# A change to a kernel

A Trainium2 kernel in Tile. Each change is traced through the code before it is run; then its result is given, and at the end why.

## The inputs

From the reference program:

~~~python
D_MODEL = 1024
BATCH = 1
SEQ = 512
DEPTH = 2
CTX_LEN = 256
GRID_W = 64
N_MIXERS = 3
N_MOD = 9
MACARON_WEIGHT = 0.5
D_FF = 256 * ((8 * D_MODEL // 3 + 255) // 256)
NORM_EPS = 1e-6
ROPE_THETA = 10000.0
Q_BLOCK = 128
DA_HEAD_DIM = 64
DA_HEADS = D_MODEL // (2 * DA_HEAD_DIM)
DA_WIDTH = DA_HEADS * 2 * DA_HEAD_DIM
HG_KEY = 128
HG_VAL = 128
HG_HEADS = D_MODEL // HG_VAL
HG_KW = HG_HEADS * HG_KEY
HG_VW = HG_HEADS * HG_VAL
HG_CHUNK = 64
GQA_HEAD_DIM = 128
GQA_Q_HEADS = D_MODEL // GQA_HEAD_DIM
GQA_KV_HEADS = GQA_Q_HEADS // 4
GQA_GROUP = GQA_Q_HEADS // GQA_KV_HEADS
GQA_Q_W = GQA_Q_HEADS * GQA_HEAD_DIM
GQA_KV_W = GQA_KV_HEADS * GQA_HEAD_DIM
N_DA = (DEPTH + N_MIXERS - 1) // N_MIXERS
N_HG = (DEPTH + N_MIXERS - 2) // N_MIXERS
N_GQA = (DEPTH + N_MIXERS - 3) // N_MIXERS
kernel_name = "hybrid_interleaved_dit_block"
_drawn_inputs = setup_inputs
def setup_inputs(seed: int = 0) -> dict:
    key = jax.random.key(seed)
    ks = jax.random.split(key, 24)
    def nrm(k, shape, scale):
        return scale * jax.random.normal(k, shape, jnp.float32)
    def gain(k, shape):
        return 1.0 + 0.02 * jax.random.normal(k, shape, jnp.float32)
    return {
        "x": nrm(ks[0], (BATCH, SEQ, D_MODEL), 1.0),
        "c": nrm(ks[1], (BATCH, D_MODEL), 1.0),
        "ctx": nrm(ks[2], (BATCH, CTX_LEN, D_MODEL), 1.0),
        "c_ctx": nrm(ks[3], (D_MODEL,), 1.0),
        "w_mod": nrm(ks[4], (DEPTH, D_MODEL, N_MOD * D_MODEL), 0.5 * D_MODEL ** -0.5),
        "b_mod": nrm(ks[5], (DEPTH, N_MOD * D_MODEL), 0.01),
        "norm_g": gain(ks[6], (DEPTH, 6, D_MODEL)),
        "ffn_w_in": nrm(ks[7], (DEPTH, 2, D_MODEL, 2 * D_FF), D_MODEL ** -0.5),
        "ffn_w_out": nrm(ks[8], (DEPTH, 2, D_FF, D_MODEL), D_FF ** -0.5),
        "da_w_qkv": nrm(ks[9], (N_DA, D_MODEL, 3 * DA_WIDTH), D_MODEL ** -0.5),
        "da_lambda": nrm(ks[10], (N_DA, 4, DA_HEAD_DIM), 0.1),
        "da_subln": gain(ks[11], (N_DA, 2 * DA_HEAD_DIM)),
        "da_w_o": nrm(ks[12], (N_DA, DA_WIDTH, D_MODEL), DA_WIDTH ** -0.5),
        "hg_w_in": nrm(ks[13], (N_HG, D_MODEL, 3 * HG_KW + 2 * HG_VW), D_MODEL ** -0.5),
        "hg_lower_bound": nrm(ks[14], (2, DEPTH, HG_KW), 0.5),
        "hg_norm": gain(ks[15], (N_HG, HG_VAL)),
        "hg_w_o": nrm(ks[16], (N_HG, HG_VW, D_MODEL), HG_VW ** -0.5),
        "gqa_w_qkv": nrm(ks[17], (N_GQA, D_MODEL, GQA_Q_W + 2 * GQA_KV_W), D_MODEL ** -0.5),
        "gqa_q_norm": gain(ks[18], (N_GQA, GQA_HEAD_DIM)),
        "gqa_k_norm": gain(ks[19], (N_GQA, GQA_HEAD_DIM)),
        "gqa_w_o": nrm(ks[20], (N_GQA, GQA_Q_W, D_MODEL), GQA_Q_W ** -0.5),
    }
def setup_inputs(seed=0):
    import zlib
    import numpy as np
    out = dict(_drawn_inputs(seed))
    spreads = {}
    factors = {'norm_g': 3.425, 'da_subln': 7.79, 'hg_lower_bound': 5.276, 'hg_norm': 8.0}
    for name, (base, spread) in spreads.items():
        noise = np.random.default_rng([zlib.crc32(name.encode()), seed]).standard_normal(out[name].shape)
        drawn = base * np.exp(spread * noise) if base else spread * noise
        out[name] = jnp.asarray(drawn.astype(out[name].dtype))
    for name, factor in factors.items():
        out[name] = (out[name] * factor).astype(out[name].dtype)
    return out
~~~

## The kernel

This version passes the check below. Parts that the changes do not touch are left out, as marked.

~~~python
import bisect
import math
from contextlib import ExitStack
import concourse.bass as bass
import concourse.tile as tile
from concourse import mybir
from concourse._compat import with_exitstack
F32 = mybir.dt.float32
F32R = mybir.dt.float32r
U32 = mybir.dt.uint32
AF = mybir.ActivationFunctionType
ALU = mybir.AluOpType
AX = mybir.AxisListType
PSUM = bass.MemoryType.PSUM
DRAM = bass.MemoryType.DRAM
P = 128
D = 1024
KC = D // P
NLAT = 512
NCTX = 256
NTOK = NLAT + NCTX
LT = NLAT // P
CT = NCTX // P
NT = LT + CT
DFF = 2816
FC = DFF // P
EPS = 1e-6
HEADS = 8
NPAIR = HEADS // 2
LAM_INIT = 0.8 - 0.6 * math.exp(-0.3 * 0)
GROUPS = [(0, 1), (1, 3), (4, 3), (7, 3), (10, 3), (13, 3), (16, 3), (19, 3)]
# ... lines 32 to 57 left out
):
    nc = tc.nc
    ctx.enter_context(tc.manual_schedule())
    def pool(name, bufs=1, space=None, side=None):
        kw = {}
        if space is not None:
            kw["space"] = space
        if side is not None:
            kw["side"] = side
        return tc.tile_pool(name=name, bufs=bufs, reuse_waits="tile", **kw)
    dram = ctx.enter_context(tc.tile_pool(name="dram", bufs=1, space=DRAM))
# ... lines 69 to 71 left out
    sm = ctx.enter_context(pool("sm", 4))
    cur = {}
    def tmp(shape, dtype=F32):
        return cur["tmp"].tile(shape, dtype, tag="tmp", name="tmp")
# ... lines 76 to 78 left out
    def ps_mm(shape):
        return mmp.tile(shape, F32, tag="mm", name="mm")
    def ps_tp(shape):
        return tpp.tile(shape, F32, tag="tp", name="tp")
    def ps_gv(shape):
        return gvp.tile(shape, F32, tag="gv", name="gv")
    x_d = dram.tile([NT, P, D], F32, name="x_d")
    gg_d = [dram.tile([2, D], F32, name=f"gg_d{i}") for i in range(6)]
    on_d = [[dram.tile([P, NTOK], F32, name=f"on_d{l}_{h}") for h in range(HEADS)] for l in range(2)]
    st_d = {
        (p, w): dram.tile([2, 2, 4, 32, NTOK], F32, name=f"st_d{p}{w}") for p in range(NPAIR) for w in "qk"
    }
    ident = per.tile([P, P], F32, name="ident")
    ones = per.tile([P, 1], F32, name="ones")
    epsc = per.tile([P, 1], F32, name="epsc")
    halfc = per.tile([P, 1], F32, name="halfc")
    cs = per.tile([P, KC, 32], F32, name="cs")
    bm = per.tile([P, 2, 9, KC], F32, name="bm")
    ng = per.tile([P, 2, 6, KC], F32, name="ng")
    modF = per.tile([P, 2, 9, KC, 2], F32, name="modF")
    Af = per.tile([P, 6, KC, 2], F32, name="Af")
    GGf = per.tile([P, 6, 2, KC], F32, name="GGf")
    craw = sm.tile([P, KC, 2], F32, name="craw", bufs=1)
# ... lines 102 to 107 left out
    class Jobs:
        def __init__(self):
            self.jobs = []
            self.pos = {}
            self.loaded = 0
            self.done = 0
            self.raws = {}
            self.res = {}
            self.limit = 0
            self.load_limit = 1 << 30
            self.gates = {}
            self.open = {True}
            self.units = []
        def add(self, key, src, shape, use, gate=None, unit=False):
            self.pos[key] = len(self.jobs)
            if gate is not None:
                self.gates[len(self.jobs)] = gate
            if unit:
                self.units.append(len(self.jobs))
            self.jobs.append((key, src, shape, use))
        def load_to(self, n):
            while self.loaded < min(n, len(self.jobs), self.load_limit):
                key, src, shape, _ = self.jobs[self.loaded]
                r = rawp.tile(shape, F32, tag="raw", name="raw")
                nc.sync.dma_start(out=r, in_=src)
                self.raws[self.loaded] = r
                self.loaded += 1
        def upto(self, n):
            n = min(n, self.limit, len(self.jobs))
            while self.done < n and self.gates.get(self.done, True) in self.open:
                self.load_to(self.done + 1)
                key, _, _, use = self.jobs[self.done]
                self.res[key] = use(self.raws.pop(self.done))
                self.done += 1
                self.load_to(self.done + 3)
        def look(self, key, ahead):
            j = bisect.bisect_right(self.units, self.pos[key]) + ahead - 1
            self.upto(self.units[min(j, len(self.units) - 1)] + 1)
        def need(self, key, ahead=0):
            self.upto(self.pos[key] + 1)
            if ahead:
                self.look(key, ahead)
            return self.res.pop(key)
    J = Jobs()
    def split(dst_hi, dst_lo, src):
        nc.scalar.copy(out=dst_hi, in_=src)
        nc.vector.tensor_tensor(out=dst_lo, in0=src, in1=dst_hi.bitcast(F32), op=ALU.subtract)
    def conv_unit(raw):
        n = raw.shape
        hl = hlp.tile([P, 2] + list(n[1:]), F32R, tag="hl", name="hl")
        split(hl[:, 0], hl[:, 1], raw)
        return hl
    def conv_wo(raw):
        hl = cur["wo"].tile([P, 2, D], F32R, tag="wo", name="wo")
        split(hl[:, 0], hl[:, 1], raw)
        return hl
    def conv_on(l, h):
        def use(raw):
            n = NTOK if l == 0 else NLAT
            o = cur["oT"][:, h] if h < 6 else cur["fp"].tile([P, 2, NTOK], F32R, tag="a", name="oa", bufs=3)
            split(o[:, 0, :n], o[:, 1, :n], raw)
            return o
        return use
    class Mods:
        def __init__(self):
            self.steps = iter(())
            self.left = 0
            self.pend = []
            self.loaded = []
        def start(self, parts, rings):
            self.parts = list(parts)
            self.todo = [(l, part, k) for (l, part) in parts for k in range(KC)]
            self.rings = rings
            self.ri = 0
            self.loaded = []
            self.left = len(parts) * (KC + 3)
            self.steps = self.run()
            for _ in rings:
                self.load()
        def load(self):
            if self.todo:
                l, part, k = self.todo.pop(0)
                pl, tag = self.rings[self.ri % len(self.rings)]
                self.ri += 1
                r = pl.tile([P, D], F32, tag=tag, name="mw", bufs={"mr": 2, "a": 3, "wo": 3}[tag])
                nc.sync.dma_start(out=r, in_=w_mod[l, k * P:(k + 1) * P, part * D:(part + 1) * D])
                self.loaded.append(r)
        def run(self):
            for (l, part) in self.parts:
# ... lines 197 to 232 left out
                if kind == 2:
                    nc.tensor.transpose(g[0:16, 0:128], GGf[:, si].rearrange("p m c -> p (m c)"), ident)
                    gt = sm.tile([16, P], F32, tag="gt", name="gt", bufs=1)
                    nc.vector.tensor_copy(gt, g[0:16, 0:128])
                    nc.gpsimd.dma_start(out=gg_d[si].rearrange("m (c p) -> (m c) p", p=P), in_=gt)
                yield
        def step(self, n=1):
            for _ in range(n):
                if self.left:
                    next(self.steps, None)
                    self.left -= 1
        def pace(self, slots):
            self.step(-(-self.left // max(slots, 1)))
    M = Mods()
    def load_gg(si):
        g = []
        for m in range(2):
            g.append(cur["mr"].tile([P, D], F32, tag="mr", name="gg"))
            nc.gpsimd.dma_start(out=g[m], in_=gg_d[si][m:m + 1, :].to_broadcast([P, D]))
        return g
    def rstd_of(src, n=1024.0):
        junk = tmp([P, D])
        ms = sm.tile([P, 1], F32, tag="ms", name="ms")
        nc.scalar.activation(out=junk, in_=src, func=AF.Square, scale=1.0 / math.sqrt(n), accum_out=ms)
        r = sm.tile([P, 1], F32, tag="rs", name="rs")
        nc.gpsimd.tensor_tensor(out=r, in0=ms, in1=epsc, op=ALU.add)
        nc.gpsimd.tensor_tensor(out=r, in0=r, in1=halfc, op=ALU.pow)
        return r
    class Ticker:
        def __init__(self):
            self.gen = None
            self.acc = 0.0
            self.every = 1.0
        def __call__(self, cost):
            self.acc += cost
            while self.acc >= self.every:
                self.acc -= self.every
                if self.gen is not None:
                    next(self.gen, None)
        def finish(self):
            if self.gen is not None:
                for _ in self.gen:
                    pass
            self.gen = None
    class Events:
        def __init__(self, events):
            self.events = sorted(events, key=lambda e: e[0])
            self.n = 0
        def __call__(self, cost=None):
            self.n += 1
            while self.events and (cost is None or self.events[0][0] <= self.n):
                self.events.pop(0)[1]()
    class Boundary:
        def __init__(self, si, y, xt, gg, nxt, nt, last=False, spill=False):
            self.si, self.y, self.xt, self.gg, self.nxt, self.nt = si, y, xt, gg, nxt, nt
            self.last, self.spill = last, spill
            self.r = {}
            self.r2 = {}
            self.hT = None
            self.units = 0
            self.rest = {}
        def stage_a(self, t):
            self.r[t] = rstd_of(self.y[:, t])
        def stage_b(self, t):
            y = self.y
            nc.vector.scalar_tensor_tensor(
                out=y[:, t], in0=y[:, t], scalar=self.r[t], in1=self.gg[0 if t < LT else 1], op0=ALU.mult, op1=ALU.mult)
            eng = nc.vector if t == self.nt - 1 else nc.gpsimd
            eng.tensor_tensor(out=self.xt[:, t], in0=self.xt[:, t], in1=y[:, t], op=ALU.add)
        def stage_n(self, t):
            xt = self.xt
            if self.last:
                nc.sync.dma_start(out=out[t * P:(t + 1) * P, :], in_=xt[:, t])
                return
            self.r2[t] = rstd_of(xt[:, t])
            if self.spill:
                nc.scalar.dma_start(out=x_d[t], in_=xt[:, t])
        def stage_c(self, t):
            if not self.last:
                nc.scalar.activation(out=self.y[:, t], in_=self.xt[:, t], func=AF.Copy, scale=self.r2[t])
# ... lines 313 to 367 left out
        def stream(self, mm):
            self.advance(2)
            self.flush(-1)
            for j in range(2 * self.nt):
                self.advance(j + 3)
                mm(j // 4, (2 * (j % 4), 2 * (j % 4) + 1))
                self.flush(j)
        def flush(self, j):
            for f, t in self.rest.get(j, ()):
                f(t)
    def new_hT():
        return per.tile([P, KC, 2, NTOK], F32R, tag="hT", name="hT")
    PASSES = ((0, 0), (0, 1), (1, 0))
    def mm_k(ps_ap, w, mv, k, nk=KC):
        for i, (a, b) in enumerate(PASSES):
            nc.tensor.matmul(
                out=ps_ap, lhsT=w[a], rhs=mv[b],
                start=(k == 0 and i == 0), stop=(k == nk - 1 and i == 2))
    def proj(w, hT, pt, a, b, tick=None):
        for k in range(KC):
            mm_k(pt, (w[:, 0, k], w[:, 1, k]), (hT[:, k, 0, a:b], hT[:, k, 1, a:b]), k)
            if tick:
                tick(3 * (b - a) / 2400.0)
    limits = {}
    def unit_src(ap, k=KC):
        return ap.rearrange("p (k f) -> p k f", k=k)
    def add_ffn(l, i):
        for c in range(FC):
            for gu in range(2):
                J.add(("w", l, i, c, gu), unit_src(w_in[l, i, c, gu]), [P, KC, P], conv_unit, unit=True)
            J.add(("wo", l, i, c), w_out[l, i, c * P:(c + 1) * P, :], [P, D], conv_wo,
                  gate=(l, i, [c0 for c0, n in GROUPS if c0 <= c < c0 + n][0]))
        limits["ffn", l, i] = len(J.jobs) + 3
# ... lines 401 to 407 left out
    def add_o(l, tag, wsrc):
        for h in range(HEADS):
            if h == 6:
                limits[tag + "o"] = len(J.jobs)
            n = NTOK if l == 0 else NLAT
            J.add((tag + "on", h), on_d[l][h][:, :n], [P, n], conv_on(l, h))
            J.add((tag + "wo", h), wsrc[h * P:(h + 1) * P, :], [P, D], conv_unit if h < 6 else conv_wo, unit=h < 6)
# ... lines 415 to 428 left out
    add_ffn(1, 1)
    def out_tile(t, aT, wos, y, firstg, tick=None, small=False):
        n = len(aT)
        po = None if small else ps_mm([P, D])
# ... lines 433 to 452 left out
    def ffn(l, i, fp, xt, B0, nt, nxt, mods, last=False, spill=False):
# ... lines 454 to 459 left out
        slots = 2 * FC - 8
        J.open.add((l, i, 0))
        for gi, (c0, gn) in enumerate(GROUPS):
            aT = []
            wos = []
            for c in range(c0, c0 + gn):
# ... lines 466 to 471 left out
                    def part(w, ps, b, ks):
                        sl = slice(256 * b, 256 * b + 256)
                        for k in ks:
                            mm_k(ps[:, sl], (w[:, 0, k], w[:, 1, k]), (B0.hT[:, k, 0, sl], B0.hT[:, k, 1, sl]), k)
                    late = []
                    def mm(b, ks):
                        part(wg, pg, b, ks)
                        if late:
                            part(wu, pu, *late.pop())
                        late.append((b, ks))
                        if b == 1 and ks[0] == 0 and mods:
                            M.start(mods, [(cur["mr"], "mr")] * 2)
                        if b == nt // 2 - 1 and ks[0] == 4:
                            J.look(("w", l, i, c, 1), 1)
# ... lines 486 to 515 left out
                a = fp.tile([P, 2, NTOK], F32R, tag="a", name="a", bufs=3)
# ... lines 517 to 524 left out
        B = Boundary(si, y, xt, gg, nxt, nt, last, spill)
        B.tail(lambda t, T: out_tile(t, aT, wos, y, False, T))
        return B
    def open_ffn(st, i):
        cur["tmp"] = st.enter_context(pool(f"tmp{i}", 3))
        cur["mr"] = st.enter_context(pool(f"mr{i}", 2))
        cur["wo"] = st.enter_context(pool(f"wo{i}", 3))
        cur["fp"] = st.enter_context(pool(f"ffn{i}"))
        return cur["fp"]
    def y_tile():
        return cur["y"].tile([P, NT, D], F32, tag="y", name="y")
    with ExitStack() as st:
# ... lines 537 to 539 left out
        xt = fp.tile([P, NT, D], F32, tag="x", name="xt")
        B0 = Boundary(None, y0, xt, None, 0, NT)
        def load_x(t):
            src = x[t * P:(t + 1) * P, :] if t < LT else xc[(t - LT) * P:(t - LT + 1) * P, :]
            nc.sync.dma_start(out=xt[:, t], in_=src)
# ... lines 545 to 558 left out
        N_, C_ = B0.stage_n, B0.stage_c
        B0.rest = {2: [(N_, 4), (N_, 5)], 3: [(C_, 4), (C_, 5)]}
        B = ffn(0, 0, fp, xt, B0, NT, 1, [(0, q) for q in range(2, 8)], spill=True)
        first = (ps_mm([P, D]), ps_mm([P, D]))
        wu = [J.need(("dqk", 0, 0, ab)) for ab in range(2)]
        def part(ab, b, ks):
            sl = slice(256 * b, 256 * b + 256)
            for k in ks:
                mm_k(first[ab][:, sl], (wu[ab][:, 0, k], wu[ab][:, 1, k]), (B.hT[:, k, 0, sl], B.hT[:, k, 1, sl]), k)
        late = []
        def mm_first(b, ks):
            part(0, b, ks)
            if late:
                part(1, *late.pop())
            late.append((b, ks))
# ... lines 574 to 576 left out
    def o_groups(tag, groups, ykey, nt, tick):
        y = cur[ykey]
        for gi, hs in enumerate(groups):
            aT = []
            wos = []
            for h in hs:
                aT.append(J.need((tag + "on", h)))
                tick(1.0)
                wos.append(J.need((tag + "wo", h)))
                tick(1.0)
            for t in range(nt):
                out_tile(t, aT, wos, y, gi == 0, tick, True)
    lamN = per.tile([P, 1], F32, name="lamN")
    sub8 = per.tile([P, 1], F32, name="sub8")
    lbv = per.tile([P, 2, HEADS], F32, name="lbv")
    oml = per.tile([P, 2, HEADS], F32, name="oml")
    hgn = per.tile([P, 1], F32, name="hgn")
    y_st = ExitStack()
    with ExitStack() as st:
        dp = st.enter_context(pool("da"))
        pst = ExitStack()
        pp = pst.enter_context(pool("dproj"))
        J.limit = limits["da"]
        J.load_limit = limits["do"]
        CSt = pp.tile([P, 2, NLAT], F32, name="CSt")
        nc.sync.dma_start(out=CSt, in_=rope_cs)
        lp = pp.tile([P, 4, 64], F32, tag="rt", name="lp", bufs=3)
        nc.sync.dma_start(out=lp, in_=da_lam.to_broadcast([P, 256]).rearrange("p (a b) -> p a b", a=4))
        nc.sync.dma_start(out=sub8, in_=da_sub)
        nc.sync.dma_start(out=hgn, in_=hg_ng)
        lb = pp.tile([P, 2, 2, HEADS], F32, tag="rt", name="lb", bufs=3)
        nc.sync.dma_start(out=lb, in_=hg_lb)
        lq = sm.tile([P, 2, 64], F32, tag="gt", name="lq", bufs=1)
        lv = lp.rearrange("p (a two) b -> p a two b", two=2)
        nc.vector.tensor_tensor(out=lq, in0=lv[:, :, 0], in1=lv[:, :, 1], op=ALU.mult)
        ls = sm.tile([P, 2], F32, tag="ls", name="ls", bufs=1)
        nc.vector.reduce_sum(out=ls, in_=lq, axis=AX.X)
        le = sm.tile([P, 2], F32, tag="le", name="le", bufs=1)
# ... lines 615 to 618 left out
        lm = sm.tile([P, 2, HEADS], F32, tag="lm", name="lm", bufs=1)
# ... lines 620 to 624 left out
        nc.vector.reciprocal(out=lm, in_=lm)
        for dd in range(2):
            nc.vector.tensor_tensor(out=lb[:, :, dd], in0=lb[:, :, dd], in1=lm, op=ALU.mult)
        nc.vector.tensor_tensor(out=lbv, in0=lb[:, :, 0], in1=lb[:, :, 1], op=ALU.add)
        nc.vector.tensor_tensor(out=lbv, in0=lbv, in1=lb[:, :, 0], op=ALU.subtract)
        nc.vector.tensor_scalar(out=oml, in0=lbv, scalar1=-1.0, scalar2=1.0, op0=ALU.mult, op1=ALU.add)
        stk = {}
        def load_stack(p, j):
            kst = dp.tile([P, NTOK], F32R, tag="kst", name="kst", bufs=3)
            qst = dp.tile([P, 2, NTOK], F32R, tag="qst", name="qst", bufs=3)
            nc.sync.dma_start(out=kst.bitcast(F32), in_=st_d[p, "k"][:, :, j].rearrange("v a i t -> (v a) i t"))
            for v in range(2):
                for dup in range(2):
                    nc.sync.dma_start(out=qst[64 * dup:64 * dup + 64, v].bitcast(F32), in_=st_d[p, "q"][v, :, j])
            stk[p, j] = (kst, qst)
        def attn(p, vh):
            items = [(hh, t) for hh in range(2) for t in range(NT)]
            state = {}
            aTs = {}
            def scores_softmax(hh, t):
                n = NTOK if t < LT else NCTX
                pts = []
                sums = sm.tile([P, 2], F32, tag="sums", name="sums")
                for m in range(2):
                    kst, qst = stk[p, 2 * hh + m]
                    sc = ps_mm([P, D])
                    for v in range(2):
                        lhs = qst[:, v, t * P:(t + 1) * P]
                        if t < LT:
                            nc.tensor.matmul(out=sc[:, 0:NLAT], lhsT=lhs, rhs=kst[:, 0:NLAT], start=(v == 0), stop=(v == 1))
                        nc.tensor.matmul(out=sc[:, n - NCTX:n], lhsT=lhs, rhs=kst[:, NLAT:NTOK], start=(v == 0), stop=(v == 1))
                    mx = sm.tile([P, 1], F32, tag="mx", name="mx")
                    nc.vector.reduce_max(out=mx, in_=sc[:, :n], axis=AX.X)
                    nm = sm.tile([P, 1], F32, tag="nm", name="nm")
                    nc.vector.tensor_scalar(out=nm, in0=mx, scalar1=-0.125, scalar2=None, op0=ALU.mult)
                    pt = dp.tile([P, NTOK], F32, tag="pt", name="pt", bufs=4)
                    nc.scalar.activation(out=pt[:, :n], in_=sc[:, :n], func=AF.Exp, scale=0.125, bias=nm,
                                         accum_out=sums[:, m:m + 1])
                    pts.append(pt)
                state[hh, t] = (pts, sums, n)
            def combine(hh, t):
                pts, sums, n = state[hh, t]
                rc = sm.tile([P, 2], F32, tag="rc", name="rc")
                nc.vector.reciprocal(out=rc, in_=sums)
                c1 = sm.tile([P, 1], F32, tag="c1", name="c1")
                nc.vector.tensor_tensor(out=c1, in0=rc[:, 1:2], in1=lamN, op=ALU.mult)
                nc.vector.tensor_scalar(out=pts[0][:, :n], in0=pts[0][:, :n], scalar1=rc[:, 0:1], scalar2=None, op0=ALU.mult)
                nc.vector.scalar_tensor_tensor(
                    out=pts[0][:, :n], in0=pts[1][:, :n], scalar=c1, in1=pts[0][:, :n], op0=ALU.mult, op1=ALU.add)
            def transp(hh, t):
                pts, _, n = state.pop((hh, t))
                nk = n // P
                if t % 2 == 0:
                    aTs[hh, t // 2] = dp.tile([P, NT, 2, 256], F32R, tag="aT", name="aT", bufs=2)
                aT = aTs[hh, t // 2]
                c = (t % 2) * P
                step = 3 if nk == NT else 2
                for k0 in range(0, nk, step):
                    tp = ps_tp([P, step, P])
                    for kk in range(step):
                        nc.tensor.transpose(tp[:, kk], pts[0][:, (k0 + kk) * P:(k0 + kk + 1) * P], ident)
                    split(aT[:, k0:k0 + step, 0, c:c + P], aT[:, k0:k0 + step, 1, c:c + P], tp)
            ofs = {}
            def av(hh, b):
                aT = aTs.pop((hh, b))
                ot = ps_gv([P, 512])
                ks = list(range(NT)) if b < 2 else [LT, LT + 1]
                for n_, kk in enumerate(ks):
                    for i_, (u, v) in enumerate(PASSES):
                        nc.tensor.matmul(
                            out=ot[:, 0:256], lhsT=vh[hh][:, kk, u], rhs=aT[:, n_, v],
                            start=(n_ == 0 and i_ == 0), stop=(n_ == len(ks) - 1 and i_ == 2))
                if b == 0:
                    ofs[hh] = dp.tile([P, NTOK], F32, tag="of", name="of", bufs=2)
                nc.scalar.copy(out=ofs[hh][:, b * 256:b * 256 + 256], in_=ot[:, 0:256])
            def finish(hh):
                of = ofs.pop(hh)
                r = sm.tile([P, NT], F32, tag="r2", name="r2", bufs=2)
                for (j0, j1) in ((0, LT), (LT, NT)):
                    sq = dp.tile([P, NLAT], F32, tag="sq", name="sq", bufs=1)
                    nc.scalar.activation(out=sq[:, 0:(j1 - j0) * P], in_=of[:, j0 * P:j1 * P], func=AF.Square)
                    yield
                    ot = ps_gv([P, 512])
                    for j in range(j1 - j0):
                        nc.tensor.matmul(out=ot[:, j:j + 1], lhsT=sq[:, j * P:(j + 1) * P], rhs=ones, start=True, stop=True)
                    nc.vector.tensor_scalar(out=r[:, j0:j1], in0=ot[:, 0:j1 - j0], scalar1=1.0 / P, scalar2=EPS,
                                            op0=ALU.mult, op1=ALU.add)
                nc.gpsimd.tensor_tensor(out=r, in0=r, in1=halfc.to_broadcast([P, NT]), op=ALU.pow)
                yield
                for (j0, j1) in ((0, LT), (LT, NT)):
                    ot = ps_gv([P, 512])
                    for j in range(j0, j1):
                        nc.tensor.matmul(out=ot[:, (j - j0) * P:(j - j0 + 1) * P], lhsT=r[:, j:j + 1].to_broadcast([P, P]),
                                         rhs=ident, start=True, stop=True)
                    nc.vector.scalar_tensor_tensor(
                        out=of[:, j0 * P:j1 * P], in0=of[:, j0 * P:j1 * P], scalar=sub8, in1=ot[:, 0:(j1 - j0) * P],
                        op0=ALU.mult, op1=ALU.mult)
                    yield
                nc.sync.dma_start(out=on_d[0][2 * p + hh], in_=of)
# ... lines 724 to 726 left out
            def work():
                if fin and next(fin[0], 1) == 1:
                    fin.pop(0)
            for idx in range(n + 2):
                if 1 <= idx <= n:
                    combine(*items[idx - 1])
                if idx >= 2:
                    h1, t1 = items[idx - 2]
                    transp(h1, t1)
                if idx < n:
                    hh, t = items[idx]
                    scores_softmax(hh, t)
                    if t == NT - 1 and hh == 0:
                        load_stack(p, 3)
                yield
                if avs:
                    h2, b2 = avs.pop()
                    av(h2, b2)
                    if b2 == 2:
                        fin.append(finish(h2))
                else:
                    work()
                if idx >= 2 and t1 % 2 == 1:
                    avs.append((h1, t1 // 2))
                yield
            h2, b2 = avs.pop()
            av(h2, b2)
            fin.append(finish(h2))
# ... lines 755 to 757 left out
        T = Ticker()
        for p in range(NPAIR):
            T.every = 47.0 / 33
            for wi, w in enumerate("qk"):
                ab_t = pp.tile([P, 2, NTOK], F32, tag="ab", name="ab_t")
                for ab in range(2):
                    if p == 0 and wi == 0:
                        nc.scalar.copy(out=ab_t[:, ab], in_=first[ab][:, 0:NTOK])
                        continue
                    u = J.need(("dqk", p, wi, ab), 2)
                    for (a0, a1) in ((0, NLAT), (NLAT, NTOK)):
                        pl = ps_tp([P, 512])
                        proj(u, hT, pl[:, 0:a1 - a0], a0, a1, T)
                        nc.scalar.copy(out=ab_t[:, ab, a0:a1], in_=pl[:, 0:a1 - a0])
                hl = pp.tile([P, 2, 2, NTOK], F32R, tag="qkhl", name="qkhl")
                for ab in range(2):
                    t1 = pp.tile([P, NLAT], F32, tag="rt", name="t1", bufs=3)
                    t2 = pp.tile([P, NLAT], F32, tag="rt", name="t2", bufs=3)
                    nc.gpsimd.tensor_tensor(out=t2, in0=ab_t[:, 1, 0:NLAT], in1=CSt[:, 1 - ab], op=ALU.mult)
                    nc.vector.tensor_tensor(out=t1, in0=ab_t[:, 0, 0:NLAT], in1=CSt[:, ab], op=ALU.mult)
                    nc.vector.tensor_tensor(out=t1, in0=t1, in1=t2, op=ALU.subtract if ab == 0 else ALU.add)
                    split(hl[:, 0, ab, 0:NLAT], hl[:, 1, ab, 0:NLAT], t1)
                split(hl[:, 0, :, NLAT:], hl[:, 1, :, NLAT:], ab_t[:, :, NLAT:])
                for v in range(2):
                    for ab in range(2):
                        nc.sync.dma_start(out=st_d[p, w][v, ab].rearrange("j i t -> (j i) t"),
                                            in_=hl[:, v, ab].bitcast(F32))
            vh = [dp.tile([P, NT, 2, P], F32R, tag="vh", name="vh", bufs=3) for _ in range(2)]
            wv = [J.need(("dv", p, 0), 1), J.need(("dv", p, 1), 1)]
            for t2_ in range(NT // 2):
# ... lines 788 to 796 left out
                for hh in range(2):
                    sl = slice(2 * t2_, 2 * t2_ + 2)
                    split(vh[hh][:, sl, 0], vh[hh][:, sl, 1], pv[:, :, hh * P:(hh + 1) * P])
            T.finish()
            for j in range(3):
                load_stack(p, j)
# ... lines 803 to 809 left out
        T.every = 50.0 / 34
        o_groups("d", [(0, 1, 2), (3, 4, 5)], "yo", NT, T)
        T.finish()
    def mixer_tail(l, tag, si, nt, nxt, fp, xp):
        for t in range(nt):
            nc.gpsimd.dma_start(out=xp[:, t], in_=x_d[t])
        gg = load_gg(si)
        J.load_limit = 1 << 30
        J.limit = limits[("da", "hg")[l] + "o2"]
        aT = [J.need((tag + "on", h)) for h in (6, 7)]
        wos = [J.need((tag + "wo", h)) for h in (6, 7)]
        B = Boundary(si, cur["yo"], xp, gg, nxt, nt)
        J.upto(J.limit)
        B.tail(lambda t, T: out_tile(t, aT, wos, cur["yo"], False, T))
        return B
    with ExitStack() as st:
        fp = open_ffn(st, 1)
        xp = fp.tile([P, NT, D], F32, tag="x", name="xp")
        B = mixer_tail(0, "d", 1, NT, 2, fp, xp)
        J.limit = limits["ffn", 0, 1]
        B = ffn(0, 1, fp, xp, B, NT, 3, [(0, 8)] + [(1, q) for q in range(0, 3)])
        J.limit = limits["ffn", 1, 0]
        B = ffn(1, 0, fp, xp, B, NT, 4, [(1, q) for q in range(3, 9)], spill=True)
        vfirst = (ps_mm([P, 4, 256]), ps_mm([P, 4, 256]))
        wv = [J.need(("hi", 0, 0)), J.need(("hi", 0, 1))]
        def part(j, b, ks):
            t = 2 * b + j
            for k in ks:
                mm_k(vfirst[j][:, b], (B.hT[:, k, 0, t * P:(t + 1) * P], B.hT[:, k, 1, t * P:(t + 1) * P]),
                     (wv[k // 4][:, 0, k % 4], wv[k // 4][:, 1, k % 4]), k)
# ... lines 840 to 844 left out
    with ExitStack() as st:
# ... lines 846 to 848 left out
        mk = hp.tile([P, 7, P], U32, name="mk")
        nc.sync.dma_start(out=mk, in_=lmask)
        def blk(ap, L):
            return ap.rearrange("p (n two l) -> p n two l", two=2, l=L)
        def scan(h, F, Kt, qv, gs, v2):
            hh = h % 2
            Qt = hp.tile([P, 2, NLAT], F32, tag="Qt", name="Qt", bufs=1)
            kd = hp.tile([P, NLAT], F32, tag="kd", name="kd", bufs=1)
# ... lines 857 to 859 left out
            att = hp.tile([P, NT, NLAT], F32, tag="att", name="att", bufs=1)
            diag = att.rearrange("p s t -> p (s t)")[:, 0:LT * (NLAT + P)].rearrange("p (i w) -> p i w", i=LT)[:, :, 0:P]
            packs = {}
            def pack(lev):
                L = 1 << (lev - 1)
                Kp = hp.tile([P, NLAT], F32, tag="Kp", name="Kp", bufs=2)
                Qp = hp.tile([P, NLAT], F32, tag="Qp", name="Qp", bufs=2)
                for d in range(2):
                    nc.scalar.copy(out=blk(Kp, L)[:, :, d], in_=blk(Kt[:, d, 0:NLAT], L)[:, :, d])
                    nc.scalar.copy(out=blk(Qp, L)[:, :, 1 - d], in_=blk(Qt[:, d], L)[:, :, 1 - d])
                packs[lev] = (Kp, Qp)
# ... lines 871 to 877 left out
            T = F
            for lev in range(1, 11):
                L = 1 << (lev - 1)
# ... lines 881 to 909 left out
                if lev < 10:
# ... lines 911 to 922 left out
                    if lev <= 8:
                        nb = NTOK // (2 * L)
                        Tn = hp.tile([P, 2, nb], F32, tag=f"T{lev % 2}", name="Tn", bufs=1)
                        Tv = T.rearrange("p d (n two) -> p d n two", two=2)
                        nc.vector.tensor_tensor(out=Tn, in0=Tv[:, :, :, 0], in1=Tv[:, :, :, 1], op=ALU.mult)
                        T = Tn
# ... lines 929 to 935 left out
            of = hp.tile([P, NLAT], F32, tag="of", name="of", bufs=1)
            nc.scalar.copy(out=of, in_=ot)
            sq = hp.tile([P, NLAT], F32, tag="sq", name="sq", bufs=1)
# ... lines 939 to 943 left out
            r = sm.tile([P, LT], F32, tag="r4", name="r4")
# ... lines 945 to 955 left out
        T = Ticker()
        v2 = None
        for h in range(HEADS):
            T.every = (33.0 + (15 if h % 2 == 0 else 0)) / 16
            if h % 2 == 0:
                v2n = hp.tile([P, NT, 256], F32, tag="v2", name="v2", bufs=2)
# ... lines 962 to 977 left out
            F = hp.tile([P, 2, NTOK], F32, tag="F", name="F", bufs=2)
            Kt = hp.tile([P, 2, NTOK], F32, tag="Kt", name="Kt", bufs=2)
            qv = hp.tile([P, NLAT], F32, tag="qv", name="qv", bufs=2)
            gs = hp.tile([P, NLAT], F32, tag="gs", name="gs", bufs=2)
# ... lines 982 to 1006 left out
        T.every = 2.0
        o_groups("h", [(0, 1, 2), (3, 4, 5)], "yo", LT, T)
        T.finish()
    with ExitStack() as st:
        fp = open_ffn(st, 2)
        xp = fp.tile([P, NT, D], F32, tag="x", name="xp")
        B = mixer_tail(1, "h", 4, LT, 5, fp, xp)
        J.limit = limits["ffn", 1, 1]
        ffn(1, 1, fp, xp, B, LT, None, [], last=True)
    y_st.close()
def _layout(inputs):
# ... lines 1018 to 1045 left out
    col = np.tile(np.arange(64, dtype=np.float32), NLAT // 64)
    ang = np.concatenate([r[:, None] * inv, col[:, None] * inv], axis=-1).astype(np.float32)
    co = np.tile(np.cos(ang.astype(np.float64)).astype(np.float32).T, (4, 1))
    si = np.tile(np.sin(ang.astype(np.float64)).astype(np.float32).T, (4, 1))
# ... lines 1050 to 1055 left out
        axis=1)
    return {k: np.ascontiguousarray(v) for k, v in a.items()}
_INS = ["x", "xc", "cT", "w_mod", "bmT", "ngT", "w_in", "w_out", "da_qk", "da_v", "da_lam", "da_sub", "da_wo",
        "hg_w", "hg_i", "hg_lb", "hg_ng", "hg_wo", "rope_cs", "eye", "lmask"]
def kernel(**inputs):
# ... lines 1061 to 1068 left out
    for name in _INS:
        arr = lay[name]
        arrays[f"in_{name}_dram"] = arr
        args.append(nc.dram_tensor(f"in_{name}_dram", arr.shape, _mybir.dt.from_np(arr.dtype), kind="ExternalInput").ap())
    o = nc.dram_tensor("out_0_dram", (NLAT, D), _mybir.dt.from_np(_np.dtype("float32")), kind="ExternalOutput").ap()
# ... lines 1074 to 1078 left out
~~~

## The check

Each version is built for the chip and then run in the instruction-level simulator with its race detector on. The run must end, and the outputs must be finite and agree with the reference within bounds. A version can fail by a data race, a semaphore race, a deadlock, NaN or inf, wrong values, a read of memory that it has not written, or a refusal by the build. The simulator fills memory that was never written with NaN and refuses most reads of bytes that still belong to an earlier tile. Tile gives a tile its slot at its first write; tiles of one tag take their slots in the order in which the code first writes them, while other ready work may be reordered; a deadlock over slots is found when the kernel is built.

## Change 1, to the kernel above

~~~diff
--- before.py
+++ after.py
@@ -263,13 +263,22 @@
             self.gen = None
             self.acc = 0.0
             self.every = 1.0
+            self.now = 0.0
+            self.due = []
+        def later(self, delay, fn):
+            self.due.append((self.now + delay, fn))
         def __call__(self, cost):
+            self.now += cost
+            while self.due and self.due[0][0] <= self.now:
+                self.due.pop(0)[1]()
             self.acc += cost
             while self.acc >= self.every:
                 self.acc -= self.every
                 if self.gen is not None:
                     next(self.gen, None)
         def finish(self):
+            while self.due:
+                self.due.pop(0)[1]()
             if self.gen is not None:
                 for _ in self.gen:
                     pass
@@ -600,11 +609,11 @@
         J.load_limit = limits["do"]
         CSt = pp.tile([P, 2, NLAT], F32, name="CSt")
         nc.sync.dma_start(out=CSt, in_=rope_cs)
-        lp = pp.tile([P, 4, 64], F32, tag="rt", name="lp", bufs=3)
+        lp = pp.tile([P, 4, 64], F32, tag="rt", name="lp", bufs=2)
         nc.sync.dma_start(out=lp, in_=da_lam.to_broadcast([P, 256]).rearrange("p (a b) -> p a b", a=4))
         nc.sync.dma_start(out=sub8, in_=da_sub)
         nc.sync.dma_start(out=hgn, in_=hg_ng)
-        lb = pp.tile([P, 2, 2, HEADS], F32, tag="rt", name="lb", bufs=3)
+        lb = pp.tile([P, 2, 2, HEADS], F32, tag="rt", name="lb", bufs=2)
         nc.sync.dma_start(out=lb, in_=hg_lb)
         lq = sm.tile([P, 2, 64], F32, tag="gt", name="lq", bufs=1)
         lv = lp.rearrange("p (a two) b -> p a two b", two=2)
@@ -629,46 +638,60 @@
         nc.vector.tensor_tensor(out=lbv, in0=lbv, in1=lb[:, :, 0], op=ALU.subtract)
         nc.vector.tensor_scalar(out=oml, in0=lbv, scalar1=-1.0, scalar2=1.0, op0=ALU.mult, op1=ALU.add)
         stk = {}
-        def load_stack(p, j):
-            kst = dp.tile([P, NTOK], F32R, tag="kst", name="kst", bufs=3)
-            qst = dp.tile([P, 2, NTOK], F32R, tag="qst", name="qst", bufs=3)
-            nc.sync.dma_start(out=kst.bitcast(F32), in_=st_d[p, "k"][:, :, j].rearrange("v a i t -> (v a) i t"))
+        def load_stack(p, hh):
+            st_ = dp.tile([P, 5, NTOK], F32R, tag="stk", name="stk", bufs=2)
+            q, k = st_d[p, "q"], st_d[p, "k"]
+            def ld(p0, n, c, src):
+                nc.sync.dma_start(out=st_[p0:p0 + n, c].bitcast(F32), in_=src)
+            j = 2 * hh
+            ld(0, 128, 0, q[:, :, j].rearrange("v a i t -> (v a) i t"))
+            for m in range(2):
+                for dup in range(2):
+                    ld(64 * dup, 64, 2 + m, k[0, :, j + m])
+                ld(64 * m, 64, 4, k[1, :, j + m])
             for v in range(2):
-                for dup in range(2):
-                    nc.sync.dma_start(out=qst[64 * dup:64 * dup + 64, v].bitcast(F32), in_=st_d[p, "q"][v, :, j])
-            stk[p, j] = (kst, qst)
+                ld(64 - 64 * v, 64, 1, q[v, :, j + 1])
+            stk[p, hh] = st_
         def attn(p, vh):
             items = [(hh, t) for hh in range(2) for t in range(NT)]
             state = {}
             aTs = {}
-            def scores_softmax(hh, t):
+            s0s = {}
+            def scores_softmax(hh, t, between):
                 n = NTOK if t < LT else NCTX
+                st_ = stk[p, hh]
+                if t == 0:
+                    s0s[hh] = sm.tile([P, NT], F32, tag="s0", name="s0", bufs=3)
+                s1 = sm.tile([P, 1], F32, tag="s1", name="s1")
+                nms, scs = [], []
+                for m in range(2):
+                    sc = ps_mm([P, D])
+                    r0 = 64 * m
+                    for i in range(2):
+                        lhs = st_[:, m, t * P:(t + 1) * P] if i == 0 else st_[r0:r0 + 64, m, t * P:(t + 1) * P]
+                        rhs = st_[:, 2 + m] if i == 0 else st_[r0:r0 + 64, 4]
+                        if t < LT:
+                            nc.tensor.matmul(out=sc[:, 0:NLAT], lhsT=lhs, rhs=rhs[:, 0:NLAT], start=(i == 0), stop=(i == 1))
+                        nc.tensor.matmul(out=sc[:, n - NCTX:n], lhsT=lhs, rhs=rhs[:, NLAT:NTOK], start=(i == 0), stop=(i == 1))
+                    nm = sm.tile([P, 1], F32, tag="nm", name="nm")
+                    nc.vector.tensor_reduce(out=nm, in_=sc[:, :n], axis=AX.X, op=ALU.max, negate=True)
+                    nms.append(nm)
+                    scs.append(sc)
+                lo = between()
                 pts = []
-                sums = sm.tile([P, 2], F32, tag="sums", name="sums")
                 for m in range(2):
-                    kst, qst = stk[p, 2 * hh + m]
-                    sc = ps_mm([P, D])
-                    for v in range(2):
-                        lhs = qst[:, v, t * P:(t + 1) * P]
-                        if t < LT:
-                            nc.tensor.matmul(out=sc[:, 0:NLAT], lhsT=lhs, rhs=kst[:, 0:NLAT], start=(v == 0), stop=(v == 1))
-                        nc.tensor.matmul(out=sc[:, n - NCTX:n], lhsT=lhs, rhs=kst[:, NLAT:NTOK], start=(v == 0), stop=(v == 1))
-                    mx = sm.tile([P, 1], F32, tag="mx", name="mx")
-                    nc.vector.reduce_max(out=mx, in_=sc[:, :n], axis=AX.X)
-                    nm = sm.tile([P, 1], F32, tag="nm", name="nm")
-                    nc.vector.tensor_scalar(out=nm, in0=mx, scalar1=-0.125, scalar2=None, op0=ALU.mult)
                     pt = dp.tile([P, NTOK], F32, tag="pt", name="pt", bufs=4)
-                    nc.scalar.activation(out=pt[:, :n], in_=sc[:, :n], func=AF.Exp, scale=0.125, bias=nm,
-                                         accum_out=sums[:, m:m + 1])
+                    nc.scalar.activation(out=pt[:, :n], in_=scs[m][:, :n], func=AF.Exp, bias=nms[m],
+                                         accum_out=s0s[hh][:, t:t + 1] if m == 0 else s1)
                     pts.append(pt)
-                state[hh, t] = (pts, sums, n)
+                lo()
+                state[hh, t] = (pts, s1, n)
             def combine(hh, t):
-                pts, sums, n = state[hh, t]
-                rc = sm.tile([P, 2], F32, tag="rc", name="rc")
-                nc.vector.reciprocal(out=rc, in_=sums)
+                pts, s1, n = state[hh, t]
+                rc = sm.tile([P, 1], F32, tag="rc", name="rc")
+                nc.vector.reciprocal(out=rc, in_=s1)
                 c1 = sm.tile([P, 1], F32, tag="c1", name="c1")
-                nc.vector.tensor_tensor(out=c1, in0=rc[:, 1:2], in1=lamN, op=ALU.mult)
-                nc.vector.tensor_scalar(out=pts[0][:, :n], in0=pts[0][:, :n], scalar1=rc[:, 0:1], scalar2=None, op0=ALU.mult)
+                nc.vector.scalar_tensor_tensor(out=c1, in0=rc, scalar=s0s[hh][:, t:t + 1], in1=lamN, op0=ALU.mult, op1=ALU.mult)
                 nc.vector.scalar_tensor_tensor(
                     out=pts[0][:, :n], in0=pts[1][:, :n], scalar=c1, in1=pts[0][:, :n], op0=ALU.mult, op1=ALU.add)
             def transp(hh, t):
@@ -679,11 +702,18 @@
                 aT = aTs[hh, t // 2]
                 c = (t % 2) * P
                 step = 3 if nk == NT else 2
+                parts = []
                 for k0 in range(0, nk, step):
                     tp = ps_tp([P, step, P])
                     for kk in range(step):
                         nc.tensor.transpose(tp[:, kk], pts[0][:, (k0 + kk) * P:(k0 + kk + 1) * P], ident)
-                    split(aT[:, k0:k0 + step, 0, c:c + P], aT[:, k0:k0 + step, 1, c:c + P], tp)
+                    hi = aT[:, k0:k0 + step, 0, c:c + P]
+                    nc.scalar.copy(out=hi, in_=tp)
+                    parts.append((aT[:, k0:k0 + step, 1, c:c + P], tp, hi.bitcast(F32)))
+                def lo():
+                    for o, i0, i1 in parts:
+                        nc.vector.tensor_tensor(out=o, in0=i0, in1=i1, op=ALU.subtract)
+                return lo
             ofs = {}
             def av(hh, b):
                 aT = aTs.pop((hh, b))
@@ -699,16 +729,19 @@
                 nc.scalar.copy(out=ofs[hh][:, b * 256:b * 256 + 256], in_=ot[:, 0:256])
             def finish(hh):
                 of = ofs.pop(hh)
+                s0 = s0s.pop(hh)
                 r = sm.tile([P, NT], F32, tag="r2", name="r2", bufs=2)
-                for (j0, j1) in ((0, LT), (LT, NT)):
-                    sq = dp.tile([P, NLAT], F32, tag="sq", name="sq", bufs=1)
-                    nc.scalar.activation(out=sq[:, 0:(j1 - j0) * P], in_=of[:, j0 * P:j1 * P], func=AF.Square)
+                e = sm.tile([P, NT], F32, tag="e2", name="e2", bufs=2)
+                nc.vector.scalar_tensor_tensor(out=e, in0=s0, scalar=EPS, in1=s0, op0=ALU.mult, op1=ALU.mult)
+                for (j0, j1) in ((0, 2), (2, 4), (4, 6)):
+                    sq = dp.tile([P, 256], F32, tag="sq", name="sq", bufs=1)
+                    nc.scalar.activation(out=sq, in_=of[:, j0 * P:j1 * P], func=AF.Square)
                     yield
                     ot = ps_gv([P, 512])
                     for j in range(j1 - j0):
                         nc.tensor.matmul(out=ot[:, j:j + 1], lhsT=sq[:, j * P:(j + 1) * P], rhs=ones, start=True, stop=True)
-                    nc.vector.tensor_scalar(out=r[:, j0:j1], in0=ot[:, 0:j1 - j0], scalar1=1.0 / P, scalar2=EPS,
-                                            op0=ALU.mult, op1=ALU.add)
+                    nc.vector.scalar_tensor_tensor(out=r[:, j0:j1], in0=ot[:, 0:j1 - j0], scalar=1.0 / P, in1=e[:, j0:j1],
+                                                   op0=ALU.mult, op1=ALU.add)
                 nc.gpsimd.tensor_tensor(out=r, in0=r, in1=halfc.to_broadcast([P, NT]), op=ALU.pow)
                 yield
                 for (j0, j1) in ((0, LT), (LT, NT)):
@@ -727,18 +760,18 @@
             def work():
                 if fin and next(fin[0], 1) == 1:
                     fin.pop(0)
-            for idx in range(n + 2):
-                if 1 <= idx <= n:
-                    combine(*items[idx - 1])
-                if idx >= 2:
-                    h1, t1 = items[idx - 2]
-                    transp(h1, t1)
+            load_stack(p, 1)
+            for idx in range(n + 1):
+                h1, t1 = items[idx - 1]
+                def between():
+                    return transp(h1, t1) if idx else (lambda: None)
                 if idx < n:
-                    hh, t = items[idx]
-                    scores_softmax(hh, t)
-                    if t == NT - 1 and hh == 0:
-                        load_stack(p, 3)
+                    scores_softmax(*items[idx], between)
+                else:
+                    between()()
                 yield
+                if idx < n:
+                    combine(*items[idx])
                 if avs:
                     h2, b2 = avs.pop()
                     av(h2, b2)
@@ -746,7 +779,7 @@
                         fin.append(finish(h2))
                 else:
                     work()
-                if idx >= 2 and t1 % 2 == 1:
+                if idx and t1 % 2 == 1:
                     avs.append((h1, t1 // 2))
                 yield
             h2, b2 = avs.pop()
@@ -757,31 +790,48 @@
                 work()
         T = Ticker()
         for p in range(NPAIR):
-            T.every = 47.0 / 33
+            T.every = 47.0 / 32
             for wi, w in enumerate("qk"):
-                ab_t = pp.tile([P, 2, NTOK], F32, tag="ab", name="ab_t")
+                ab_t = None
+                qs = 0.125 if w == "q" else 1.0
                 for ab in range(2):
                     if p == 0 and wi == 0:
-                        nc.scalar.copy(out=ab_t[:, ab], in_=first[ab][:, 0:NTOK])
+                        if ab_t is None:
+                            ab_t = pp.tile([P, 2, NTOK], F32, tag="ab", name="ab_t")
+                        nc.scalar.activation(out=ab_t[:, ab], in_=first[ab][:, 0:NTOK], func=AF.Copy, scale=qs)
                         continue
                     u = J.need(("dqk", p, wi, ab), 2)
                     for (a0, a1) in ((0, NLAT), (NLAT, NTOK)):
                         pl = ps_tp([P, 512])
                         proj(u, hT, pl[:, 0:a1 - a0], a0, a1, T)
-                        nc.scalar.copy(out=ab_t[:, ab, a0:a1], in_=pl[:, 0:a1 - a0])
+                        if ab_t is None:
+                            ab_t = pp.tile([P, 2, NTOK], F32, tag="ab", name="ab_t")
+                        nc.scalar.activation(out=ab_t[:, ab, a0:a1], in_=pl[:, 0:a1 - a0], func=AF.Copy, scale=qs)
                 hl = pp.tile([P, 2, 2, NTOK], F32R, tag="qkhl", name="qkhl")
-                for ab in range(2):
-                    t1 = pp.tile([P, NLAT], F32, tag="rt", name="t1", bufs=3)
-                    t2 = pp.tile([P, NLAT], F32, tag="rt", name="t2", bufs=3)
+                def rotated(ab, t1, hl=hl):
+                    split(hl[:, 0, ab, 0:NLAT], hl[:, 1, ab, 0:NLAT], t1)
+                def stored(ab_t=ab_t, hl=hl, w=w, p=p):
+                    split(hl[:, 0, :, NLAT:], hl[:, 1, :, NLAT:], ab_t[:, :, NLAT:])
+                    nc.sync.dma_start(out=st_d[p, w].rearrange("v a j i t -> (j i) (v a) t"),
+                                      in_=hl.rearrange("p v a t -> p (v a) t").bitcast(F32))
+                    if w == "k":
+                        load_stack(p, 0)
+                def rotate(ab, ab_t=ab_t):
+                    t1 = pp.tile([P, NLAT], F32, tag="rt", name="t1", bufs=2)
+                    t2 = pp.tile([P, NLAT], F32, tag="rt", name="t2", bufs=2)
+                    nc.gpsimd.tensor_tensor(out=t1, in0=ab_t[:, 0, 0:NLAT], in1=CSt[:, ab], op=ALU.mult)
                     nc.gpsimd.tensor_tensor(out=t2, in0=ab_t[:, 1, 0:NLAT], in1=CSt[:, 1 - ab], op=ALU.mult)
-                    nc.vector.tensor_tensor(out=t1, in0=ab_t[:, 0, 0:NLAT], in1=CSt[:, ab], op=ALU.mult)
-                    nc.vector.tensor_tensor(out=t1, in0=t1, in1=t2, op=ALU.subtract if ab == 0 else ALU.add)
-                    split(hl[:, 0, ab, 0:NLAT], hl[:, 1, ab, 0:NLAT], t1)
-                split(hl[:, 0, :, NLAT:], hl[:, 1, :, NLAT:], ab_t[:, :, NLAT:])
-                for v in range(2):
-                    for ab in range(2):
-                        nc.sync.dma_start(out=st_d[p, w][v, ab].rearrange("j i t -> (j i) t"),
-                                            in_=hl[:, v, ab].bitcast(F32))
+                    nc.gpsimd.tensor_tensor(out=t1, in0=t1, in1=t2, op=ALU.subtract if ab == 0 else ALU.add)
+                    return t1
+                def first_half(t1, hl=hl, rotate=rotate, rotated=rotated):
+                    rotated(0, t1, hl)
+                    t1 = rotate(1)
+                    def second_half(hl=hl, rotated=rotated, stored=stored):
+                        rotated(1, t1, hl)
+                        stored()
+                    T.later(2.5, second_half)
+                t1 = rotate(0)
+                T.later(2.4, lambda t1=t1, f=first_half: f(t1))
             vh = [dp.tile([P, NT, 2, P], F32R, tag="vh", name="vh", bufs=3) for _ in range(2)]
             wv = [J.need(("dv", p, 0), 1), J.need(("dv", p, 1), 1)]
             for t2_ in range(NT // 2):
@@ -798,8 +848,6 @@
                     sl = slice(2 * t2_, 2 * t2_ + 2)
                     split(vh[hh][:, sl, 0], vh[hh][:, sl, 1], pv[:, :, hh * P:(hh + 1) * P])
             T.finish()
-            for j in range(3):
-                load_stack(p, j)
             T.gen = attn(p, vh)
         pst.close()
         cur["y"] = y_st.enter_context(pool("y1", 1, side="right"))
~~~

### Trace

1. Hunks in order.
- `Ticker` gains `now`, `due` and `later`; `finish` drains `due` before the generator.
- Tag `rt` goes from 3 bufs to 2.
- `load_stack(p, hh)` fills one `stk` tile `[P, 5, NTOK]`, bufs 2, replacing `kst`/`qst`.
- `scores_softmax` holds two `mm` tiles, calls `between()`, then Exp; new tags `s0`, `s1`; `negate=True`.
- `combine` scales only P1, by lamN·s0/s1.
- `transp` defers its low-part subtractions.
- `finish` uses `e2` and three 256-wide squares.
- The attention loop has one trip fewer.
- Projection: q scaled by 0.125, late `ab_t`, rotation on GpSimd and deferred, one store DMA per w, `load_stack(p, 0)` in `stored`.

2. Stack contents. `st_d` is (v, a, j, i, t). Plane 0 holds q of j=2hh: hi in partitions 0-63, lo in 64-127. Plane 1, from `ld(64 - 64 * v, 64, 1, ...)`, holds lo in 0-63 and hi in 64-127. Planes 2 and 3 hold k hi in both halves. Plane 4 holds k lo of j in 0-63 and of j+1 in 64-127. Every byte of the five planes is written. For m=0, i=0 gives qhi·khi + qlo·khi, and i=1 uses rows 0-63, qhi·klo. For m=1, i=1 uses rows 64-127: plane 1 hi against plane 4 lo of j+1. The products are right; only lo·lo is dropped, as in `PASSES`.

3. Do the 64-row matmuls collide in PSUM? m=0 uses rows 0-63 into its own `sc`, m=1 rows 64-127 into another, and full-height matmuls stand between them. The warning in the Trainium skill's PSUM page concerns different row tiles of one tiling mode in one bank; no bank receives both 64-row tiles here without its earlier tile having been read out first. Within one bank the pair is a 128-row then a 64-row matmul, and the TensorE page has matmuls complete in program order.

4. Store DMA. `"v a j i t -> (j i) (v a) t"`: j stride 32·768 and i stride 768 merge; v stride 256·768 and a stride 128·768 merge. The source is `[128, 4, 768]`, contiguous per partition. Shapes match, and partitions come from dim 0.

5. Algebra. P0 + P1·lamN·s0/s1 equals s0 times the old matrix, so each token's output is scaled by s0. `e` = EPS·s0², `r` = (sumsq/P + e)^-0.5, and r·of equals the old result. The s0 column index is the token tile, as in `r`. All six columns are written by `accum_out` before `finish(hh)` starts: item t=5 is idx 5 (or 11), its `av` comes at idx 7 (or after the loop). s0 ≥ 1 since the maximum contributes 1, so no zero arises. q's factor 0.125 reaches both latent and context columns, and Exp drops its scale; bias is -max. If `negate` negates the reduced maximum, this agrees; its definition is not printed.

6. Does deferral let `ab_t` (one buffer) be overwritten before its last read? A 512-column proj ticks 0.64 eight times. `first_half` is due at 2.4 and runs at 2.56; `second_half` is due at 5.06 and runs at 5.12, the eighth tick. The next `ab_t` is first written after that proj. So `stored`, the last reader, is traced before it, with 0.06 to spare against rounding near 1e-14. For k followed by the next p's q, `T.finish()` drains `due`, including an entry appended by `first_half`. `hl` is likewise released in time.

7. `rt` with 2 slots. lp and lb are last read before the first `rotate` in the printed code. `rotated(0, t1)` precedes `rotate(1)`, so at most t1 and t2 live together. Closures: `rotate`, `hl`, `ab_t`, `w`, `p` are bound by defaults; `second_half` closes over its own `t1`. Closed.

8. `stk` with 2 slots. Order is (p,0), (p,1), (p+1,0). For p ≥ 1 the k `stored` comes near 30.72 + 5 of tick cost, over 20 generator steps of 47/32 each. Scores of hh=0 end at step 11. So (p-1,0) has no reader left untraced, even if `due` is drained only at finish. (p,1) loads at the generator's first step, after finish has run attn(p-1) out. No backward wait on the sync queue.

9. `mm` pressure: both `sc` tiles are held through `between()`. Exp of m=0 stands behind the transposes' hi copies on ScalarE, so a third mm holder opened around a tick would close a cycle with two buffers. Printed holders around ticks are `pl = ps_tp(...)`, and `o_groups` passes `small=True`, for which `po` is None. `pv` (within the dv lines) and the pool sizes are left out. No printed line shows a conflict.

10. `tp` pressure: `transp` takes two tp tiles while `pl` may hold one. With three slots nothing waits. With two, the second transpose group waits for the first's `lo`. That DVE subtraction needs only the first hi copy, earlier on ScalarE, and the two reductions of scores already issued on PE. No queue closes a cycle; the scheduler may order the subtraction while PE waits. The pool's size is left out.

11. Loop ends. idx=0: `h1, t1 = items[-1]` is unused, since `between` gives a no-op and `if idx and` guards. A middle trip, idx 6: scores (1,0), transposes (0,5), appends (0,2), popped at idx 7. idx 12: no scores, `between()()`, append (1,2), popped after the loop. Each `combine` precedes its `transp`; `pt` needs four at most, the old pair being read by transposes traced before the new pair's Exp.

12. Space: `stk` 30720 against 27648 bytes (+3072), `sq` -1024, `rt` -2048: zero net while both pools live. After `pst.close()` dp is 2048 larger; pp was 4096+6144+12288+4096 = 26624 and y1 needs 24576, so y1 alone fits in what pp frees. What else is opened in the left-out lines cannot be added. Small tags change by some tens of bytes.

13. Operands: `r` takes one PSUM input; the GpSimd rotation touches only SBUF; the `lo` subtraction has one PSUM input; ScalarE Copy with scale from PSUM into SBUF is plain. The stack loads wait for the DRAM store through Tile's tracking, so no unordered DRAM read appears.

14. Weighing: no certain fault was found. The riskiest new access is the doubled hold of `mm` and `tp` tiles inside `scores_softmax`, supported by `pl = ps_tp([P, 512])` and by the subtraction's independence from the second transpose group. The `ab_t` reuse is closed by its creation after `proj`. A pass is forecast, with a slot deadlock as the main remaining risk.

Verdict before the run: it passes the check (chance of passing: 77 in 100).

### Result

The version passed the check.

## Why change 1 passed

A near version deadlocked:

~~~text
DeadlockException: Deadlock detected!
Tile ab_t_4801 (needed by I-4802, InstActivation from kernel.py::809) is waiting for a slot of tag 'ab' of pool 'dproj' (bufs=1); all of that tag's slots are held by ab_t_4750.
Tile tp_4865 (needed by I-4866, InstMatmult from kernel.py::392) is waiting for a slot of tag 'tp' (without tag= or offset=, a tile's tag is its name) of pool 'ps_tp' (bufs=3); all of that tag's slots are held by tp_4769, tp_4803, tp_4839.
If the tiles on a line above must be live at the same time, raise bufs= for their tag or give some of them another tag.
  line 1122, in kernel: with _tile.TileContext(nc) as tc:
~~~

From that version to this one:

~~~diff
--- before.py
+++ after.py
@@ -830,7 +830,7 @@
                         rotated(1, t1, hl)
                         stored()
-                    T.later(3.0, second_half)
+                    T.later(2.5, second_half)
                 t1 = rotate(0)
-                T.later(2.5, lambda t1=t1, f=first_half: f(t1))
+                T.later(2.4, lambda t1=t1, f=first_half: f(t1))
             vh = [dp.tile([P, NT, 2, P], F32R, tag="vh", name="vh", bufs=3) for _ in range(2)]
             wv = [J.need(("dv", p, 0), 1), J.need(("dv", p, 1), 1)]
~~~

The tightest place is tag `ab` of pool `dproj`, which the near version's message shows with bufs=1. The last reader of an `ab_t` is the split of its context columns in `stored`, which is now deferred. A 512-column `proj` ticks 3·512/2400 = 0.64 eight times, 5.12 in all, and only then is the next `ab_t` first written.

In this version `first_half` is due at 2.4 and runs at 2.56. `T.later(2.5, second_half)` is then due at 5.06 and runs on the eighth tick, so the old tile's last reader is traced before the new tile's first write.

In the near version `first_half` also ran at 2.56, but a delay of 3.0 gave 5.56. That is past 5.12, so `stored` came at 5.76, inside the 256-column `proj`. `I-4802`, the activation writing `ab_t_4801`, then waited for `ab_t_4750`, whose release needs a ScalarE copy traced behind `I-4802` on the same in-order queue. The three held `tp` tiles are likely successive `pl` tiles: the first is read by `I-4802` itself, and the evacuations of the other two stood behind it. After k, `T.finish()` drains `due`. The rule of one slot until the last reader comes from the message and the code.

On a chip. No chip run of this version is shown, and a pass in the simulator leaves that open.

The trace in hindsight. Step 6 decided it, with the right reuse, the right tick arithmetic and the right margin of 0.06. One statement is too strong. Step 10: "With three slots nothing waits"; the message shows bufs=3 and `tp_4865` waiting there, so a fourth tile waits for a release. The progress of `lo`, argued in the same step, is what matters. The result settles, for the build and the simulator, the left-out pool sizes in steps 9 and 10, the space in step 12 and the sense of `negate` that step 5 left open. Step 14 ranked the doubled `mm` and `tp` hold as riskiest; the near run shows that the `ab_t` timing was the place that broke.

To carry over. When, under `tc.manual_schedule()`, the last reader of a single-slot tile is deferred by a tick-cost timer, add up the ticks and check that it is traced before the next tile of that tag is first written, since an in-order queue can otherwise put the release behind the waiter.
